# A change to a kernel

A Trainium2 kernel in Tile. Each change is traced through the code before it is run; then its result is given, and at the end why.

## The inputs

From the reference program:

~~~python
D_MODEL = 2048
BATCH = 1
SEQ = 256
DEPTH = 1
GRID_W = 64
CTX_LEN = 256
RWKV_HEADS = 16
RWKV_HEAD_DIM = 64
RWKV_DIM = RWKV_HEADS * RWKV_HEAD_DIM
DECAY_LORA = 96
AAA_LORA = 96
GATE_LORA = 256
RWKV_COLS = 3 * RWKV_DIM + 2 * DECAY_LORA + 2 * AAA_LORA + GATE_LORA
DIFF_HEADS = 8
DIFF_QK_DIM = 64
DIFF_V_DIM = 2 * DIFF_QK_DIM
DIFF_DIM = DIFF_HEADS * DIFF_V_DIM
DIFF_QK_COLS = DIFF_HEADS * 2 * DIFF_QK_DIM
DIFF_COLS = 2 * DIFF_QK_COLS + DIFF_DIM
DIFF_SCALE = DIFF_QK_DIM ** -0.5
ROPE_THETA = 10000.0
Q_BLOCK = 128
GATE_COLS = 2 * D_MODEL
N_IN = RWKV_COLS + DIFF_COLS + GATE_COLS
N_GROUPS = 4
EXPERTS_PER_GROUP = 8
N_EXPERTS = N_GROUPS * EXPERTS_PER_GROUP
TOP_K = 2
D_EXPERT = 512
MOE_BLOCK = 128
NORM_EPS = 1e-6
SUBLN_EPS = 1e-5
LNX_EPS = 64e-5
kernel_name = "hybrid_rwkv7_diffattn_hmoe_dit"
_first_inputs = setup_inputs
_narrow_inputs = setup_inputs
~~~

The reference program's inputs, by name, type and shape:

~~~text
x: float32 [1, 256, 2048]
c: float32 [1, 2048]
ctx: float32 [1, 256, 2048]
c_ctx: float32 [2048]
ada_w: float32 [1, 2048, 12288]
ada_b: float32 [1, 12288]
norm1_g: float32 [1, 2048]
norm2_g: float32 [1, 2048]
w_in: float32 [1, 2048, 10880]
shift_mu: float32 [1, 3712]
rwkv_w0: float32 [1, 2, 1024]
rwkv_w2: float32 [1, 2, 96, 1024]
rwkv_a0: float32 [1, 2, 1024]
rwkv_a2: float32 [1, 2, 96, 1024]
rwkv_g2: float32 [1, 256, 1024]
rwkv_k_k: float32 [1, 1024]
rwkv_k_a: float32 [1, 1024]
rwkv_r_k: float32 [1, 16, 64]
rwkv_lnx_g: float32 [1, 1024]
rwkv_lnx_b: float32 [1, 1024]
qn_g: float32 [1, 64]
kn_g: float32 [1, 64]
diff_lambda: float32 [1, 4, 64]
subln_g: float32 [1, 128]
w_pa: float32 [1, 1024, 2048]
w_pb: float32 [1, 1024, 2048]
w_out: float32 [1, 2048, 2048]
router_g_w: float32 [1, 2048, 4]
router_g_b: float32 [1, 4]
router_e_w: float32 [1, 2048, 32]
router_e_b: float32 [1, 32]
exp_w1: float32 [1, 32, 2048, 512]
exp_w3: float32 [1, 32, 2048, 512]
exp_w2: float32 [1, 32, 512, 2048]
~~~

## The kernel

This version passes the check below. Parts that the changes do not touch are left out, as marked.

~~~python
import math
from contextlib import ExitStack
import numpy as np
import concourse.bass as bass
import concourse.tile as tile
from concourse import mybir
F32 = mybir.dt.float32
F32R = mybir.dt.float32r
I32 = mybir.dt.int32
AF = mybir.ActivationFunctionType
ALU = mybir.AluOpType
AX = mybir.AxisListType
PSUM = bass.MemoryType.PSUM
DRAM = bass.MemoryType.DRAM
P = 128
D = 2048
KT = 16
T = 256
TT = 512
O_DIFF = 3712
O_GATE = 6784
C = 64
H2 = (slice(0, 64), slice(64, 128))
NC = 8
E = 32
FF = 512
SLOTS = 64
NS = [slice(c, c + 512) for c in range(0, D, 512)]
KC = 2
RAW, RAWB = 12, 8
SPL = 4
RAW0, LOOK0 = 5, 8
BLOCKS = [(0, 512), (512, 512), (1024, 512), (1536, 256), (1792, 256)]
ADA0 = 4
ADA = 192
ADAV = 6
WB = 8
PP = {}
# ... lines 39 to 43 left out
NPP = _o
CST = {}
# ... lines 46 to 50 left out
NCST = _o
# ... lines 52 to 55 left out
    def put(n, v):
        o, w = CST[n]
        c[:, o:o + w] = v
# ... lines 59 to 74 left out
def rope_tables():
    inv = (10000.0 ** (-np.arange(0, 32, 2, dtype=np.float32) / 32)).astype(np.float32)
    tok = np.arange(T)
    ang = np.stack([tok // 64, tok % 64], 1).astype(np.float32)[:, :, None] * inv
    cs, sn = np.cos(ang), np.sin(ang)
    cs = np.stack([cs, cs], 2).reshape(T, 64)
    sn = np.stack([-sn, sn], 2).reshape(T, 64)
    t = [x.reshape(2, P, 64).transpose(1, 0, 2).reshape(P, 128) for x in (cs, sn)]
    return np.ascontiguousarray(np.concatenate(t, 1).astype(np.float32))
def pack_params(a):
    p = np.zeros((P, NPP), np.float32)
    def put(n, v):
        o, w = PP[n]
        p[:, o:o + w] = np.asarray(v).reshape(-1, P).T
# ... lines 89 to 101 left out
def fm_parts(w, kt, col, M):
    return [(w, k0, KC, col, 2 * M) for k0 in range(0, kt, KC)]
def tm_parts(col):
    return [("w_in", k0, KC, col, 256) for k0 in range(0, KT, KC)]
def first_parts(s, c, w):
    return [("ada_w", k0, 1024 // w, s * D + c, w) for k0 in range(0, KT, 1024 // w)]
def rest_parts(c):
    return [("ada_w", k, 1, c + h * 512, 512) for k in range(KT) for h in range(2)]
def wout_parts(c, w):
    return [("w_out", k0, 512 // w, c, w) for k0 in range(0, KT, 512 // w)]
# ... lines 112 to 130 left out
PARTS, NPARTS = all_parts()
def pack_parts(a):
    out = np.empty(NPARTS, np.float32)
    for (w, k0, nk, c, n), o in PARTS.items():
        b = np.asarray(a[w])[0, k0 * P:(k0 + nk) * P, c:c + n].reshape(nk, P, n)
        out[o:o + P * nk * n].reshape(P, nk, n)[:] = b.transpose(1, 0, 2)
    return out
def host_inputs(a):
    h = {k: np.ascontiguousarray(a[k]) for k in DIRECT}
    h["pp"] = pack_params(a)
    h["cst"] = constants()
    h["rope"] = rope_tables()
    h["wr"] = np.ascontiguousarray(np.concatenate([np.asarray(a["router_g_w"])[0], np.asarray(a["router_e_w"])[0]], 1))
    h["br"] = np.ascontiguousarray(np.concatenate([np.asarray(a["router_g_b"])[0], np.asarray(a["router_e_b"])[0]]))
    for n in ("exp_w1", "exp_w3"):
        h[n] = np.ascontiguousarray(np.asarray(a[n])[0].reshape(E, 4, 4, P, FF).transpose(0, 1, 3, 2, 4))
    h["exp_w2"] = np.ascontiguousarray(np.asarray(a["exp_w2"])[0].reshape(E, 4, P, 4, 512).transpose(0, 3, 2, 1, 4))
    h["ws"] = pack_parts(a)
    return h
DIRECT = ["x", "ctx", "ada_b", "norm2_g", "rwkv_w2", "rwkv_a2", "rwkv_g2", "qn_g", "kn_g", "diff_lambda"]
def f32(ap):
    return ap.bitcast(F32)
class Body:
    def __init__(self, tc, I, out, dbg=None, stop=None):
        self.tc, self.nc, self.I, self.out = tc, tc.nc, I, out
        self.dbg = dbg or {}
        self.stop = stop
        with ExitStack() as es:
            self.es = es
            self.run()
    def pool(self, name, bufs=1, space=None, es=None, side=None):
        kw = {} if space is None else {"space": space}
        if side is not None:
            kw["side"] = side
        if space != DRAM:
            kw["reuse_waits"] = "tile"
        return (es or self.es).enter_context(self.tc.tile_pool(name=name, bufs=bufs, **kw))
    def tap(self, name, ap):
        if name in self.dbg:
            self.nc.sync.dma_start(self.dbg[name], ap)
    def run(self):
        nc, I = self.nc, self.I
# ... lines 173 to 176 left out
        self.sh2c = cp.tile([P, KT], F32, name="sh2c")
        self.B = {}
        for n, v in (("one", 1.0), ("mhalf", -0.5), ("e12", 1e-12), ("e6", 1e-6), ("e5", 1e-5), ("lnx", 64e-5)):
            self.B[n] = cp.tile([P, 1], F32, name="c_" + n)
            nc.vector.memset(self.B[n], v)
        self.scr = self.pool("scratch", space=DRAM)
        self.mod = self.scr.tile([4, D], F32, name="mod")
# ... lines 184 to 190 left out
    def consts(self, pool, a, b):
        t = pool.tile([P, b - a], F32, name=f"cst{a}")
        self.nc.sync.dma_start(t, self.I["cst"][:, a:b])
        self.K.update({n: t[:, o - a:o - a + w] for n, (o, w) in CST.items() if a <= o < b})
    def mixer(self, es):
        nc, I = self.nc, self.I
        hxx = self.pool("hxx", es=es)
        self.place = {n: [hxx.tile([P, 8, T], F32R, name=f"x{n}{i}") for i in range(2)] for n in "dr"}
# ... lines 199 to 201 left out
        self.pp = self.cp.tile([P, NPP], F32, name="pp")
# ... lines 203 to 206 left out
        self.yr = self.scr.tile([P, 6, T], F32, name="yr")
        self.yd = self.scr.tile([P, 8, T], F32, name="yd")
        self.nyr = 0
        self.gate = [self.scr.tile([P, T], F32, name=f"gate_{i}") for i in range(32)]
        self.plan()
        with ExitStack() as es1:
            esc, est, esq = ExitStack(), ExitStack(), ExitStack()
            hxc = self.pool("hxc", es=esc, side="right")
            ch = hxc.tile([P, KT, T], F32R, name="ch")
            cl = hxc.tile([P, KT, T], F32R, name="cl")
# ... lines 217 to 251 left out
    def plan(self):
        win = "w_in"
        S = []
        self.lora, self.kvr = [], {}
        self.dq, self.dk, self.dv = [], [], []
        def mark(name):
            return [(None, False, name, 0.0)]
        def tm(off, toks, dst, g, place=None):
            return self.tm_steps(win, O_DIFF + off + g * 256, toks, dst, ("dq", "dk", "dv")[off // 1024] + str(g), place)
        def fm(f, names):
            return self.fm_steps(win, KT, f * P, P, names, lambda acc: self.spill(acc, f, len(names)))
        cx, xc = (2, 3), (2, 3, 0, 1)
        first = [tm(1024, xc, self.dk, g, 2 * g) for g in range(3)]
# ... lines 265 to 272 left out
        A = tm(1024, xc, self.dk, 3)
# ... lines 274 to 284 left out
        B = []
# ... lines 286 to 297 left out
        self.back = self.stream()
    def spread(self, a, b):
        out, n, t, total = [], 0, 0.0, sum(s[3] for s in a)
        for s in a:
            out.append(s)
            t += s[3]
            while n * total < t * len(b) - 1e-3:
                out.append(b[n])
                n += 1
        return out
    def stream(self):
# ... lines 309 to 313 left out
        for src, split, fn, _ in self.steps:
# ... lines 315 to 320 left out
            while len(raw) < min(max(at, early) + RAW, len(wanted)) and (len(raw) >= early or self.free):
# ... lines 322 to 327 left out
                if len(raw) >= early:
                    t = self.wp.tile(shape, F32, tag="raw", name="raw", bufs=RAWB)
                else:
                    used.append(self.free.pop(0))
                    if used[-1] is None:
                        t = self.sp.tile(shape, F32, tag="raw", name="raw", bufs=RAW0)
# ... lines 334 to 337 left out
            while len(parts) < min(at + (LOOK0 if at < early else SPL), len(raw)):
# ... lines 339 to 342 left out
                if wanted[len(parts) - 1][1]:
                    parts[-1] = [self.wp.tile(list(t.shape), F32R, tag=n, name=n, bufs=SPL) for n in ("whi", "wlo")]
# ... lines 345 to 350 left out
    def step(self):
        w = next(self.back)
        if isinstance(w, str):
            self.done.add(w)
            if w in ("hx", "ctx", "rw", "end"):
                self.at = w
        return w
    def until(self, mark):
        while mark not in self.done:
            assert self.at is None
            self.step()
        self.at = None
    def fill(self, us):
        self.credit += us
        while self.credit > 0 and self.at is None:
            w = self.step()
            if not isinstance(w, str):
                self.credit -= w
        if self.at is not None:
            self.credit = 0.0
    def interleave(self, fore, scale):
        while True:
            try:
                w = next(fore)
            except StopIteration as e:
                return e.value
            if isinstance(w, str):
                while w not in self.done:
                    assert self.at is None
                    self.fill(0.5)
            else:
                self.fill(w * scale)
    def fm_steps(self, w, kt, col, M, names, finish, begin=None):
        nc = self.nc
        np_ = len(names)
        acc = []
        def fn(k0, hi, lo):
            if k0 == 0:
                if begin is not None:
                    begin()
                if np_ == 2:
                    acc.extend(self.psa.tile([P, 512], F32, tag="acc", name="acc") for _ in range(2))
                else:
                    bank = self.psa.tile([P, 512], F32, tag="acc", name="acc")
# ... lines 395 to 416 left out
    def tm_steps(self, w, col, toks, dst, name, place=None):
        nc = self.nc
        acc = []
        def fn(k0, hi, lo):
            if k0 == 0:
                acc.extend(self.psa.tile([P, 512], F32, tag="acc", name="acc") for _ in range(len(toks) // 2))
# ... lines 423 to 437 left out
            if k0 + KC == KT:
                out = self.scr.tile([P, len(toks), 256], F32, name=name)
# ... lines 440 to 449 left out
    def part(self, x):
        n = x[2] * x[4]
        return self.I["ws"][PARTS[x]:PARTS[x] + P * n].rearrange("(p k n) -> p k n", p=P, k=x[2])
    def after(self, m, last):
        self.tc.add_manual_dep(m.ins, last.ins.name, mybir.DependencyInfo(mybir.DependencyClass.NoSync,
                                                                          mybir.DependencyReason.DATA), reason="order")
    def evac(self):
        return self.wp.tile([P, 256], F32, tag="ev", name="ev", bufs=2)
    def shifted(self, acc, M, names, idx, n):
        for j, a in enumerate(acc):
            i = idx + j
            yield self.shift(a, M, self.S[names + "_h"][:M, i:i + 1], self.S[names + "_1"][:M, i:i + 1], n)
    def spill(self, acc, f, n):
        for j, o in enumerate(self.shifted(acc, P, "mu", f, n)):
            d = self.scr.tile([P, n * T], F32, name=f"kvr{f + j}")
            self.nc.sync.dma_start(d, o.rearrange("p s t -> p (s t)"))
            self.kvr[f + j] = d
    def low_rank(self, acc, p):
        for o in self.shifted(acc, 96, "mul", p * 2, 2):
            if p == 0:
                self.sigmoid(o[:96], o[:96], scale=-2.0)
                self.nc.vector.tensor_scalar(o[:96], o[:96], 2.0, -1.0, ALU.mult, ALU.add)
            d = self.scr.tile([96, TT], F32, name=f"lora{len(self.lora)}")
            self.nc.sync.dma_start(d, o[:96].rearrange("p s t -> p (s t)"))
            self.lora.append(d)
    def gate_low(self, acc):
        self.dg = self.scr.tile([P, 2, T], F32, name="dg")
        for j, o in enumerate(self.shifted(acc, P, "mug", 0, 1)):
            self.sigmoid(o, o)
            self.nc.sync.dma_start(self.dg[:, j, :], o[:, 0, :])
    def gates(self, acc, f):
        for j, a in enumerate(acc):
            ev = self.evac()
            self.sigmoid(a, ev)
            self.nc.sync.dma_start(self.gate[f + j], ev)
    def ada_rest(self):
        nc, I = self.nc, self.I
        steps = []
        for s in range(8):
            bank = []
            c0 = 4096 + s * 1024
            def fn(raw, k, h, bank=bank, c0=c0, s=s):
                end = k == KT - 1 and h == 1
                if k == 0 and h == 0:
                    bank.append(self.psd.tile([P, 256], F32, tag="ada", name="ada"))
                    if s < ADAV:
                        bank.append(self.sh.tile([P, 4, 256], F32, tag="ada", name="ada"))
# ... lines 497 to 512 left out
                if end:
# ... lines 514 to 518 left out
                    if s // 2 == 1:
                        pt = self.ps.tile([P, 512], F32, tag="ps", name="pt")
# ... lines 521 to 532 left out
    def ada_first(self, c, w):
        n = 1024 // w
        steps = []
        for s in range(2):
            bank = []
            def fn(raw, k0, s=s, bank=bank):
                if k0 == 0:
                    bank.append(self.ps.tile([P, 512], F32, tag="ps", name="ada")[:, 0:w])
                for k in range(k0, k0 + n):
                    j = slice(k % 4 * 32, k % 4 * 32 + 32)
                    self.nc.tensor.matmul(bank[0][j, :], self.cs[:, k, :], raw[:, k - k0, :], start=(k < 4), stop=(k >= KT - 4),
                                          tile_position=(0, j.start))
                yield 0.5
                if k0 + n == KT:
                    if s == 0 and c == 0:
                        self.tokens()
                    self.modulate(c // P, w // P, s, bank[0])
# ... lines 550 to 552 left out
    def startup(self):
        nc, I, V, cp, sp = self.nc, self.I, self.V, self.cp, self.sp
        self.xt = xt = sp.tile([P, 4, D], F32, name="xt")
# ... lines 556 to 558 left out
        self.cs = cs = cp.tile([P, KT, 32], F32, name="cs")
        nc.gpsimd.memset(cs, 0.0)
        for r, n in enumerate(("c", "cc")):
            u = sp.tile([P, KT], F32, tag="u", name="u", bufs=2)
            self.sigmoid(V[n], u)
            nc.vector.tensor_tensor(cs[:, :, r], u, V[n], ALU.mult)
        self.xn = xn = sp.tile([P, KT, TT], F32, name="xn")
        for i in range(4):
            ss = sp.tile([P, 1], F32, tag="ss", name="ss", bufs=4)
            nc.scalar.activation(xn[:, 4 * i:4 * i + 4, :], xt[:, i, :].rearrange("p (a b) -> p a b", a=4), AF.Square,
                                 accum_out=ss)
            rs = sp.tile([P, 1], F32, tag="rs", name="rs", bufs=4)
            self.rsqrt_exact(ss, rs, 1.0 / D, self.B["e6"], sp)
            nc.vector.tensor_scalar(xt[:, i, :], xt[:, i, :], rs, None, ALU.mult)
        self.ms = sp.tile([P, 2, KT, 2], F32, name="ms")
    def tokens(self):
        nc = self.nc
        for k in range(KT):
            pt = self.psa.tile([P, 512], F32, tag="acc", name="pt")
            for i in range(4):
                nc.tensor.transpose(pt[:, i * P:(i + 1) * P], self.xt[:, i, k * P:(k + 1) * P], self.ident)
            if k % 2:
                nc.vector.tensor_copy(self.xn[:, k, :], pt)
            else:
                nc.scalar.copy(self.xn[:, k, :], pt)
        self.free += [self.xt[:, i, j:j + 1024] for i in range(4) for j in range(0, D, 1024)]
    def modulate(self, k0, n, s, bank):
        nc, V, xn = self.nc, self.V, self.xn
        row = self.sp.tile([P, 512], F32, tag="row", name="row", bufs=2)[:, 0:n * P]
        nc.scalar.copy(row, bank)
        pt = self.ps.tile([P, 512], F32, tag="ps", name="pt")[:, 0:n * P]
# ... lines 590 to 608 left out
    def half(self, n):
        def fn(raw, i, m):
            hi, lo = self.place[n]
            self.split(raw, hi[:, i:i + m], lo[:, i:i + m])
            yield 0.0
        def src(i, m):
            return self.yd[:, i:i + m] if n == "d" else self.yr[:, i:i + m] if self.nyr >= i + m else None
        return [(lambda i=i: src(i, 2), False, lambda raw, i=i: fn(raw, i, 2), 0.0) for i in range(0, 8 if n == "d" else 6, 2)]
    def merge_steps(self, f, b):
        nc = self.nc
        g = []
        def begin():
            for j in range(2):
                g.append([])
                for c in range(b, 2):
                    t = self.mp.tile([P, T], F32, tag=f"g{c}", name=f"g{c}", bufs=2)
                    nc.sync.dma_start(t, self.gate[c * KT + f + j])
                    g[j].append(t)
        def finish(acc):
            for j in range(2):
                t = g[j][0]
                nc.vector.tensor_tensor(t, t, acc[j], ALU.mult)
                if b == 1:
                    nc.sync.dma_start(self.gate[KT + f + j], t)
                else:
                    nc.vector.tensor_tensor(t, t, g[j][1], ALU.add)
                    self.split(t, *self.mixed(f + j))
        return self.fm_steps(("w_pa", "w_pb")[b], 8, f * P, P, "rd"[b], finish, begin)
    def mixed(self, k):
        return [a[k % 8] for a in self.hl["d" if k < 8 else "m"]]
    def merge(self):
        nc, I = self.nc, self.I
        self.xp = self.pool("xres", side="right")
        self.xr = self.xp.tile([P, 2, D], F32, name="xr")
        self.xa = self.xp.tile([P, 2, D], F32, name="xa")
# ... lines 644 to 647 left out
        with ExitStack() as es:
# ... lines 649 to 652 left out
            t = [mx.tile([P, 8, T], F32R, name=n) for n in ("mxh", "mxl")]
# ... lines 654 to 659 left out
    def wout_steps(self):
        nc = self.nc
        S = []
        rb = [None]
        blocks = [(0, 512), (512, 512), (1024, 512), (1536, 256), (1792, 256)]
        for n, (c0, wd) in enumerate(blocks):
# ... lines 666 to 668 left out
            def fn(k0, hi, lo, n=n, ns=ns, acc=acc, g=g, wd=wd, kn=kn, end=end):
                if k0 == 0:
                    acc.extend(self.psa.tile([P, 512], F32, tag="acc", name="acc")[:, 0:wd] for _ in range(2))
                    g.extend(self.mq.tile([P, 512], F32, tag=t, name=t)[:, 0:wd] for t in ("gt1", "sc2", "g2"))
# ... lines 673 to 688 left out
                if k0 + kn == KT:
                    for i in range(2):
                        for r, x in ((g[2], self.xa), (g[0], self.xr))[1 - end:]:
                            t = self.mq.tile([P, 512], F32, tag="t", name="t", bufs=2)[:, 0:wd]
# ... lines 693 to 703 left out
    def router_inputs(self):
        nc, I, mp = self.nc, self.I, self.mq
        self.ss = mp.tile([P, 2, 5], F32, name="ss")
        self.wr = mp.tile([P, KT, 36], F32, name="wr")
        nc.sync.dma_start(self.wr, I["wr"].rearrange("(k p) n -> p k n", p=P))
        brt = mp.tile([36, 1], F32, name="brt")
        nc.sync.dma_start(brt, I["br"].unsqueeze(1))
        self.pl = self.psl.tile([P, 512], F32, tag="pl", name="pl")
        pt = self.ps.tile([P, 512], F32, tag="ps", name="pt")
        for k in range(KT):
            nc.tensor.matmul(pt[0:36, 0:1], self.wr[:, k, :], self.sh2c[:, k:k + 1], start=(k == 0), stop=(k == KT - 1))
        lc = mp.tile([36, P], F32, name="lc")
        nc.vector.tensor_scalar(lc, self.K["ones"][0:36], pt[0:36, 0:1], brt, ALU.mult, ALU.add)
        nc.tensor.transpose(pt[:, 128:164], lc, self.ident[0:36, 0:36])
        self.lcs = mp.tile([P, 36], F32, name="lcs")
        nc.vector.tensor_copy(self.lcs, pt[:, 128:164])
    def router_block(self, c0, wd, last):
        nc = self.nc
        hts = []
        for k in range(0, wd, T):
            pt = self.ps.tile([P, 512], F32, tag="ps", name="pt")
# ... lines 725 to 728 left out
            hts.append(self.mq.tile([P, 2, T], F32, tag="ht", name="ht", bufs=2))
# ... lines 730 to 736 left out
        if last:
            lt = self.mq.tile([36, T], F32, name="lt")
            nc.scalar.copy(lt, self.pl[0:36, 0:T])
            self.pt = self.ps.tile([P, 512], F32, tag="ps", name="pt")
# ... lines 741 to 747 left out
    def router_last(self, c0, wd):
        nc = self.nc
        for i in range(2):
            pt = self.ps.tile([P, 512], F32, tag="ps", name="pt")[:, 0:wd]
            for k in range(0, wd, P):
                nc.tensor.transpose(pt[:, k:k + P], self.xa[:, i, c0 + k:c0 + k + P], self.ident)
            ht = self.mq.tile([P, 512], F32, tag="ht", name="ht", bufs=2)[:, 0:wd]
# ... lines 755 to 761 left out
    def router_outputs(self):
        nc, mp = self.nc, self.mq
        self.rs = self.xp.tile([P, 2], F32, name="rs2")
        self.lg = self.xp.tile([P, 2, 36], F32, name="lg")
        ss = mp.tile([P, 2], F32, name="ssum")
        nc.vector.tensor_reduce(ss, self.ss, AX.X, ALU.add)
        self.rsqrt_exact(ss, self.rs, 1.0 / D, self.B["e6"], mp)
        for i in range(2):
            nc.vector.scalar_tensor_tensor(self.lg[:, i], self.pt[:, i * 36:i * 36 + 36], self.rs[:, i:i + 1], self.lcs,
                                           ALU.mult, ALU.add)
    def derived(self):
        nc, V, cp = self.nc, self.V, self.cp
        self.S = {}
        def der(name, src, mul, add):
            w = PP[src][1]
            t = cp.tile([P, w], F32, name="d_" + name)
            nc.vector.tensor_scalar(t, V[src], mul, add, ALU.mult, ALU.add)
            self.S[name] = t
# ... lines 780 to 786 left out
        self.zb = cp.tile([1, TT], mybir.dt.bfloat16, name="zb")
        nc.vector.memset(self.zb, 0.0)
        t = cp.tile([P, P], F32, name="bmean")
        nc.vector.tensor_scalar_mul(t, self.K["bones"], 1.0 / 64)
        self.bmean = t
    def sigmoid(self, src, dst, scale=-1.0, nbias=0.0, post=None):
        nc = self.nc
        n = dst.shape[0]
        nc.scalar.activation(dst, src, AF.Exp, scale=scale, bias=nbias)
        nc.vector.tensor_scalar_min(dst, dst, 1e30)
        nc.scalar.activation(dst, dst, AF.Ln, bias=self.B["one"][:n])
        nc.scalar.activation(dst, dst, AF.Exp, scale=-1.0, bias=0.0 if post is None else post[:n])
    def rsqrt(self, src, dst, scale, eps):
        nc = self.nc
        n = dst.shape[0]
        nc.scalar.activation(dst, src, AF.Ln, scale=scale, bias=eps[:n])
        nc.scalar.activation(dst, dst, AF.Exp, scale=-0.5)
    def rsqrt_exact(self, src, dst, scale, eps, pool):
        nc = self.nc
        self.rsqrt(src, dst, scale, eps)
        t = pool.tile(list(dst.shape), F32, tag="nwt", name="nwt", bufs=2)
        u = pool.tile(list(dst.shape), F32, tag="nwu", name="nwu", bufs=2)
        nc.vector.tensor_scalar(t, src, scale, eps, ALU.mult, ALU.add)
        nc.vector.tensor_tensor(u, dst, dst, ALU.mult)
        nc.vector.tensor_tensor(t, t, u, ALU.mult)
        nc.vector.tensor_scalar(t, t, -0.5, 1.5, ALU.mult, ALU.add)
        nc.vector.tensor_tensor(dst, dst, t, ALU.mult)
    def split(self, src, hi, lo, eng=None):
        self.nc.scalar.copy(hi, src)
        (eng or self.nc.vector).tensor_tensor(lo, src, f32(hi), ALU.subtract)
    def shift(self, acc, M, mu_h, mu_1, n):
        nc = self.nc
        pad = self.sh.tile([P, n, 258], F32, tag="pad", name="pad")
        nc.gpsimd.memset(pad[:M, :n, 0:1], 0.0)
        nc.gpsimd.memset(pad[:M, :n, 257:258], 0.0)
        src = acc[:M, :n * T].rearrange("p (s t) -> p s t", s=n)
        nc.scalar.copy(pad[:M, :n, 1:257], src)
        nb = self.sh.tile([P, n, T], F32, tag="nb", name="nb")
        nc.gpsimd.tensor_tensor(nb[:M, :n, :], pad[:M, :n, 0:256], pad[:M, :n, 2:258], ALU.add)
        out = self.sh.tile([P, n, T], F32, tag="own", name="own")
# ... lines 827 to 829 left out
    def rwkv_all(self, st):
        nc, tail = self.nc, iter(())
        for q in range(4):
            for w in self.within(st[0]):
                yield w * (0.8408 if q < 3 else 0.0)
            yield from self.braid(self.within(st[1]), tail, q)
            nxt = yield from self.deltas(st, q)
            tail = self.tail(st, q)
            st = nxt
        yield "x"
        yield from tail
    def feats(self, q):
        self.ce = self.rwt("ce", [P, 2, 2, NC], 2)
        a = yield from self.feat(2 * q)
        b = yield from self.feat(2 * q + 1)
        return a, b
    def braid(self, a, b, q):
        live = [a, b]
        while live:
            for g in list(live):
                w = next(g, None)
                if w is None:
                    live.remove(g)
                else:
                    yield w if isinstance(w, str) else w * (0.77 if q < 3 else 1.2705) * (1.0 if len(live) == 1 else 0.5)
    def feat(self, hp):
        nc, I, S, V, K = self.nc, self.I, self.S, self.V, self.K
        pst, tl = self.pst, self.rwt
# ... lines 858 to 863 left out
        for base, nm, n in ((8, "k", TT), (16, "v", TT), (0, "r", T)):
# ... lines 865 to 868 left out
        nc.scalar.activation(sq, k, AF.Square, scale=col(V["kk"]))
# ... lines 870 to 944 left out
    def within(self, st):
        nc, K = self.nc, self.K
        pst, tl = self.pst, self.rwt
        o, kq, pr = st["o"], st["kq"], st["pr"]
        st["A"] = A = self.rb.tile([P, 2, NC, 2, C], F32, tag=f"A{o}", name="A")
        st["M"] = M = self.rb.tile([P, 2, 4, 2, C], F32, tag=f"M{o}", name="M")
        if o == 0:
            self.dg16 = self.rb.tile([P, 2, 16, 32], F32, tag="s", name="diag")
        for d in range(2):
            n = "0" if d == 0 else str(1 + o)
            bd = self.rb.tile([P, 2 * NC, P], F32, tag=f"vu{d}", name="bd")
# ... lines 956 to 982 left out
        st["kt"] = kt = self.rb.tile([P, 2 * NC, P], F32, tag=f"kt{o}", name="kt")
# ... lines 984 to 992 left out
    def values(self, st):
        nc, pst = self.nc, self.pst
        o, v, A = st["o"], st["v"], st["A"]
        vs, us = H2[o], H2[1 - o]
        st["vu"] = vu = self.rb.tile([P, 2 * NC, P], F32, tag=f"vu{o}", name="vu")
# ... lines 998 to 1017 left out
    def deltas(self, st, q):
        nc, K = self.nc, self.K
        pst, tl, ident = self.pst, self.rwt, self.ident
        def side():
            for s in st:
                yield from self.values(s)
# ... lines 1024 to 1033 left out
        def ahead(n):
            for _ in range(n):
                try:
                    w = next(fe)
                except StopIteration as e:
                    if e.value is not None:
                        nxt[0] = e.value
                    return
                if isinstance(w, str):
                    yield w
        py = self.psx.tile([P, 512], F32, tag="py", name="py")
        nc.tensor.matmul(py, self.zb[:, 0:P], self.zb, start=True, stop=False)
        state = self.rb.tile([P, 2, 2, 2, C], F32, tag="s", name="state")
# ... lines 1047 to 1121 left out
        nc, I, V, K = self.nc, self.I, self.V, self.K
        pst, tl = self.pst, self.rwt
# ... lines 1124 to 1143 left out
        pg = pst("pg")
# ... lines 1145 to 1163 left out
    def rows(self, o, i):
        return slice((1 - o) * 64 + 32 * i, (1 - o) * 64 + 32 * i + 32)
    def inverse(self, As):
        nc, tl, pst = self.nc, self.rwt, self.pst
        NB = 2 * NC * 2
# ... lines 1169 to 1183 left out
        ZT = H = tl("ZT", [P, NB, 32], tag="b3")
        nc.vector.transpose(ZT.rearrange("p n s -> p s n"), z)
        Z = self.rb.tile([P, NB, 32], F32, tag="s", name="Z")
# ... lines 1187 to 1208 left out
    def pst(self, name):
        return self.ps.tile([P, 512], F32, tag="ps", name=name)
    def rwt(self, name, shape, bufs=1, tag=None):
        return self.rw.tile(shape, F32, tag=tag or name, name=name, bufs=bufs)
    def diff(self):
        nc, I, K = self.nc, self.I, self.K
        df = self.df
        pst = self.pst
        def tl(name, shape, bufs=1, tag=None):
            return df.tile(shape, F32, tag=tag or name, name=name, bufs=bufs)
# ... lines 1219 to 1354 left out
    def route(self, lg, tl):
        nc, K = self.nc, self.K
        V = nc.vector
        g, e = lg[:, :, 0:4], lg[:, :, 4:36]
        gm = tl("gm", [P, 2])
        V.tensor_reduce(gm, g, AX.X, ALU.max)
        u = tl("u", [P, 2, 4])
        for a in range(2):
            V.scalar_tensor_tensor(u[:, a], g[:, a], gm[:, a:a + 1], K["rev"][:, 4:8], ALU.is_equal, ALU.mult)
        x = tl("x", [P, 2])
        V.tensor_reduce(x, u, AX.X, ALU.max)
        og = tl("og", [P, 2, 4])
        V.tensor_tensor(og, u, x.unsqueeze(2).to_broadcast([P, 2, 4]), ALU.is_equal)
# ... lines 1368 to 1371 left out
        es = tl("es", [P, 2, 8])
        V.tensor_reduce(es, em.rearrange("p a g x -> p a x g"), AX.X, ALU.add)
        c = tl("c", [P, 2, 8, 16])
        for a in range(2):
# ... lines 1376 to 1380 left out
            V.tensor_tensor(c[:, a, :, 8:16], c[:, a, :, 8:16], K["before"].rearrange("p (j k) -> p j k", j=8), ALU.mult)
        rank = tl("rank", [P, 2, 8])
        V.tensor_reduce(rank, c, AX.X, ALU.add)
        s8 = tl("s8", [P, 2, 8])
        V.tensor_scalar(s8, rank, 1.5, None, ALU.is_lt)
        S = tl("S", [P, 2, E])
        def spread(src, dst):
            for a in range(2):
                V.tensor_tensor(dst[:, a].rearrange("p (g x) -> p g x", g=4), src[:, a].unsqueeze(1).to_broadcast([P, 4, 8]),
                                og[:, a].unsqueeze(2).to_broadcast([P, 4, 8]), ALU.mult)
        spread(s8, S)
        def gates():
            ge = tl("ge", [P, 2, 4])
            V.tensor_tensor(ge, g, gm.unsqueeze(2).to_broadcast([P, 2, 4]), ALU.subtract)
            nc.scalar.activation(ge, ge, AF.Exp)
            oh = [tl(f"oh{i}", [P, 2, 8]) for i in range(2)]
            for i in range(2):
                V.tensor_scalar(oh[i], rank, float(i), None, ALU.is_equal)
            m = [tl(f"m{i}", [P, 2]) for i in range(2)]
            V.tensor_reduce(m[0], es, AX.X, ALU.max)
            t8 = tl("t8", [P, 2, 8])
            V.tensor_tensor(t8, oh[1], es, ALU.mult)
            V.tensor_reduce(m[1], t8, AX.X, ALU.add)
            w = tl("w", [P, 2, 2])
            V.tensor_tensor(w[:, :, 1], m[1], m[0], ALU.subtract)
            nc.scalar.activation(w[:, :, 1], w[:, :, 1], AF.Exp)
            pg = tl("pg", [P, 2])
            V.tensor_reduce(pg, ge, AX.X, ALU.add)
            V.reciprocal(pg, pg)
            V.tensor_scalar_add(w[:, :, 0], w[:, :, 1], 1.0)
            V.reciprocal(w[:, :, 0], w[:, :, 0])
            V.tensor_tensor(w[:, :, 0], w[:, :, 0], pg, ALU.mult)
            V.tensor_tensor(w[:, :, 1], w[:, :, 1], w[:, :, 0], ALU.mult)
            g8 = tl("g8", [P, 2, 8])
            V.tensor_tensor(g8, oh[0], w[:, :, 0:1].to_broadcast([P, 2, 8]), ALU.mult)
            V.tensor_tensor(t8, oh[1], w[:, :, 1:2].to_broadcast([P, 2, 8]), ALU.mult)
            V.tensor_tensor(g8, g8, t8, ALU.add)
            G = tl("G", [P, 2, E])
            spread(g8, G)
            return G
        return S, gates
    def moe(self, es):
        nc, I, K, sh2c = self.nc, self.I, self.K, self.sh2c
        mo = self.pool("mo", es=es)
        ps = self.pool("mps", 2, PSUM, es=es)
        def tl(name, shape, bufs=1, tag=None, dt=F32):
            return mo.tile(shape, dt, tag=tag or name, name=name, bufs=bufs)
        def pst(tag, bufs=2):
            return ps.tile([P, 512], F32, tag=tag, name="p" + tag, bufs=bufs)
        xr, xa = self.xr, self.xa
        rp = lambda n, s: tl("r_" + n, s)
        for n in ("d0", "d1", "r0", "r1"):
            tl(n, [P, 4, 512])
        wx = tl("acc", [P, 2, 4, 512])
        for n in range(1, 4):
            tl(f"w{n}", [P, 4, 512])
        S0, gates = self.route(self.lg, rp)
        slots = ["w"] * WB + ["r0", "r1", "w3", "d0", "d1", "w1", "w2"]
        first = slots + [wx[:, 0], wx[:, 1], "hg"]
        R = tl("R", [P, 2, E])
        for i in range(2):
            pr = pst("t")
            if i:
                nc.tensor.matmul(pr[:, 0:E], K["ones"], S0[:, 0, :], start=True, stop=False)
            nc.tensor.matmul(pr[:, 0:E], K["ltri"], S0[:, i, :], start=(i == 0), stop=True)
            nc.vector.scalar_tensor_tensor(R[:, i, :], pr[:, 0:E], 1.0, S0[:, i, :], ALU.add, ALU.mult)
        def chosen(e0):
            pe = tl("pe", [P, 2, P], 2)
            for i in range(2):
                for e in range(2):
                    nc.vector.tensor_scalar(pe[:, i, e * 64:e * 64 + 64], K["iota1"][:, 0:SLOTS], R[:, i, e0 + e:e0 + e + 1],
                                            self.rs[:, i:i + 1], ALU.is_equal, ALU.mult)
            return pe
        pe = chosen(0)
        G = gates()
        self.tap("G", G)
        chunks, prev = [0], [None]
        def weights(src):
            n = chunks[0]
            chunks[0] += 1
            c = first[n] if n < len(first) else slots[(n - len(first)) % len(slots)]
            if c == "w":
                c = self.ring.tile([P, 4, 512], F32, tag="w", name="w", bufs=WB)
            elif isinstance(c, str):
                c = tl(c, [P, 4, 512], 2 if c == "hg" else 1)
            m = nc.sync.dma_start(c, src)
            if 0 < n < len(first):
                self.after(m, prev[0])
            prev[0] = m
            return c
        def gather(pe, hg, k4):
            p = pst("t")
            for k in range(4):
                for i in range(2):
                    nc.tensor.matmul(p[:, k * P:(k + 1) * P], xa[:, i, (k4 + k) * P:(k4 + k + 1) * P], pe[:, i, :],
                                     start=(i == 0), stop=(i == 1))
            nc.vector.tensor_tensor(hg[:, k4:k4 + 4, :], p.rearrange("p (k s) -> p k s", k=4),
                                    sh2c[:, k4:k4 + 4].unsqueeze(2).to_broadcast([P, 4, P]), ALU.add)
        def scatter(pg):
            pt = pst("t")
            for i in range(2):
                nc.tensor.transpose(pt[:, i * P:(i + 1) * P], pg[:, i, :], self.ident)
            pgT = tl("pgT", [P, T])
            nc.scalar.copy(pgT, pt[:, 0:T])
            return pgT
        def hidden(a1, a3):
            hm = tl("hm", [P, FF], 2)
            nc.scalar.activation(hm, a1, AF.Silu)
            nc.vector.tensor_tensor(hm, hm, a3, ALU.mult)
            pt = pst("t")
            for f in range(4):
                nc.tensor.transpose(pt[:, f * P:(f + 1) * P], hm[:, f * P:(f + 1) * P], self.ident)
            hT = tl("hT", [P, 4, P], 2)
            nc.scalar.copy(hT, pt.rearrange("p (f s) -> p f s", f=4))
            return hT
        def gate2():
            gt2 = tl("gt2", [P, D], 2, tag="hg")
            nc.sync.dma_start(gt2, self.mod[3:4, :].to_broadcast([P, D]))
            return gt2
        def gated(src, gt2, i, ns):
            t = tl("t", [P, 512], 2, tag="hm")[:, 0:ns.stop - ns.start]
            nc.vector.tensor_tensor(t, src, gt2[:, ns], ALU.mult)
            nc.vector.tensor_tensor(xr[:, i, ns], xr[:, i, ns], t, ALU.add)
        def store(i, ns):
            nc.sync.dma_start(self.out[0, i * P:(i + 1) * P, ns], xr[:, i, ns])
        for pi in range(E // 2):
            e0, last = pi * 2, pi == E // 2 - 1
            pg = tl("pg", [P, 2, P], 2)
            for i in range(2):
                for e in range(2):
                    nc.vector.tensor_scalar(pg[:, i, e * 64:e * 64 + 64], K["iota1"][:, 0:SLOTS], R[:, i, e0 + e:e0 + e + 1],
                                            G[:, i, e0 + e:e0 + e + 1], ALU.is_equal, ALU.mult)
            hg = tl("hg", [P, KT, P], 2)
            act = []
            for nm in ("exp_w1", "exp_w3"):
                a = pst("a")
                for k4 in range(0, KT, 4):
                    if nm == "exp_w1":
                        gather(pe, hg, k4)
                    w = [weights(I[nm][e0 + e, k4 // 4])
                         for e in range(2)]
                    for k in range(4):
                        for e in range(2):
                            es_ = slice(e * 64, e * 64 + 64)
                            nc.tensor.matmul(a[es_, :], hg[:, k4 + k, es_], w[e][:, k, :], start=(k4 + k == 0),
                                             stop=(k4 + k == KT - 1), tile_position=(0, e * 64))
                act.append(a)
                if last and nm == "exp_w1":
                    gt2 = gate2()
                    for ns in NS:
                        for i in range(2):
                            gated(acc[:, i, ns], gt2, i, ns)
            if pi == 0:
                acc = tl("acc", [P, 2, D])
            if not last:
                pe = chosen(e0 + 2)
            pgT = scatter(pg)
            hT = hidden(*act)
            src = lambda e, ns: I["exp_w2"][e0 + e, ns.start // 512]
            ws = [[weights(src(e, ns)) for e in range(2)] for ns in NS] if last else []
            for n, ns in enumerate(NS):
                w = ws[n] if last else [weights(src(e, ns)) for e in range(2)]
                for hs in (slice(0, 256), slice(256, 512)) if last and n == 3 else (slice(0, 512),):
                    wd = hs.stop - hs.start
                    os = slice(ns.start + hs.start, ns.start + hs.stop)
                    o = pst("o")[:, 0:wd]
                    for f in range(4):
                        for e in range(2):
                            es_ = slice(e * 64, e * 64 + 64)
                            nc.tensor.matmul(o[es_, :], hT[:, f, es_], w[e][:, f, hs], start=(f == 0), stop=(f == 3),
                                             tile_position=(0, e * 64))
                    ob = tl("ob", [P, 512], 2)[:, 0:wd]
                    nc.scalar.copy(ob, o)
                    for i in range(2):
                        y = pst("y")[:, 0:wd]
                        nc.tensor.matmul(y, pgT[:, i * P:(i + 1) * P], ob, start=True, stop=True)
                        if pi == 0:
                            nc.vector.tensor_copy(acc[:, i, os], y)
                        elif last:
                            gated(y, gt2, i, os)
                            store(i, os)
                        else:
                            nc.vector.tensor_tensor(acc[:, i, os], acc[:, i, os], y, ALU.add)
# ... lines 1564 to 1566 left out
        most = tl("most", [P, 1])
        nc.vector.tensor_reduce(most, pc[:, 0:E], AX.X, ALU.max)
        mosti = tl("mosti", [P, 1], dt=I32)
        nc.vector.tensor_copy(mosti, most)
        most = nc.values_load(mosti[0:1, 0:1], min_val=0, max_val=T)
        with self.tc.If(most > SLOTS):
            nc.vector.memset(acc, 0.0)
            with self.tc.For_i(0, E, 1) as e:
                rc = tl("rc", [P, 2, 1])
                gc = tl("gc", [P, 2, 1])
                nc.vector.tensor_copy(rc, R[:, :, bass.ds(e, 1)])
                nc.vector.tensor_copy(gc, G[:, :, bass.ds(e, 1)])
                for b in range(2):
                    pe = tl("pe", [P, 2, P], 2)
                    pg = tl("pg", [P, 2, P], 2)
                    nc.vector.tensor_scalar_add(rc, rc, -float(SLOTS if b == 0 else P))
                    for i in range(2):
                        nc.vector.tensor_tensor(pe[:, i], K["iota1"], rc[:, i].to_broadcast([P, P]), ALU.is_equal)
                        nc.vector.tensor_tensor(pg[:, i], pe[:, i], gc[:, i].to_broadcast([P, P]), ALU.mult)
                        nc.vector.tensor_scalar(pe[:, i], pe[:, i], self.rs[:, i:i + 1], None, ALU.mult)
                    hg = tl("hg", [P, KT, P], 2)
                    for k4 in range(0, KT, 4):
                        gather(pe, hg, k4)
                    act = []
                    for nm in ("exp_w1", "exp_w3"):
                        a = pst("a")
                        for k4 in range(0, KT, 4):
                            c = weights(I[nm][bass.ds(e, 1), k4 // 4].rearrange("o p k f -> p (o k) f"))
                            for k in range(4):
                                nc.tensor.matmul(a, hg[:, k4 + k, :], c[:, k, :], start=(k4 + k == 0),
                                                 stop=(k4 + k == KT - 1))
                        act.append(a)
                    pgT = scatter(pg)
                    hT = hidden(*act)
                    for n in range(4):
                        ns = slice(n * 512, n * 512 + 512)
                        o = pst("o")
                        c = weights(I["exp_w2"][bass.ds(e, 1), n].rearrange("o p f n -> p (o f) n"))
                        for f in range(4):
                            nc.tensor.matmul(o, hT[:, f, :], c[:, f, :], start=(f == 0), stop=(f == 3))
                        ob = tl("ob", [P, 512], 2)
                        nc.scalar.copy(ob, o)
                        for i in range(2):
                            y = pst("y")
                            nc.tensor.matmul(y, pgT[:, i * P:(i + 1) * P], ob, start=True, stop=True)
                            nc.vector.tensor_tensor(acc[:, i, ns], acc[:, i, ns], y, ALU.add)
            gt2 = gate2()
            for ns in NS:
                for i in range(2):
                    gated(acc[:, i, ns], gt2, i, ns)
                    store(i, ns)
def kernel(**inputs):
    import concourse.bacc as bacc
# ... lines 1620 to 1623 left out
    for k, a in arrays.items():
        feed[f"in_{k}_dram"] = a
        ins[k] = nc.dram_tensor(f"in_{k}_dram", a.shape, mybir.dt.from_np(a.dtype), kind="ExternalInput").ap()
    out = nc.dram_tensor("out_0_dram", (1, T, D), F32, kind="ExternalOutput").ap()
# ... lines 1628 to 1632 left out
~~~

## The check

Each version is built for the chip and then run in the instruction-level simulator with its race detector on. The run must end, and the outputs must be finite and agree with the reference within bounds. A version can fail by a data race, a semaphore race, a deadlock, NaN or inf, wrong values, a read of memory that it has not written, or a refusal by the build. The simulator fills memory that was never written with NaN and refuses most reads of bytes that still belong to an earlier tile. Tile gives a tile its slot at its first write; tiles of one tag take their slots in the order in which the code first writes them, while other ready work may be reordered; a deadlock over slots is found when the kernel is built.

## Change 1, to the kernel above

~~~diff
--- before.py
+++ after.py
@@ -1451,7 +1451,8 @@
                     nc.vector.tensor_scalar(pe[:, i, e * 64:e * 64 + 64], K["iota1"][:, 0:SLOTS], R[:, i, e0 + e:e0 + e + 1],
                                             self.rs[:, i:i + 1], ALU.is_equal, ALU.mult)
             return pe
-        pe = chosen(0)
+        pe0 = chosen(0)
+        pe1 = chosen(2)
         G = gates()
         self.tap("G", G)
         chunks, prev = [0], [None]
@@ -1476,17 +1477,17 @@
                                      start=(i == 0), stop=(i == 1))
             nc.vector.tensor_tensor(hg[:, k4:k4 + 4, :], p.rearrange("p (k s) -> p k s", k=4),
                                     sh2c[:, k4:k4 + 4].unsqueeze(2).to_broadcast([P, 4, P]), ALU.add)
-        def scatter(pg):
+        def gates_of(pg):
             pt = pst("t")
             for i in range(2):
                 nc.tensor.transpose(pt[:, i * P:(i + 1) * P], pg[:, i, :], self.ident)
-            pgT = tl("pgT", [P, T])
-            nc.scalar.copy(pgT, pt[:, 0:T])
-            return pgT
-        def hidden(a1, a3):
+            return pt[:, 0:T]
+        def product(a1, a3):
             hm = tl("hm", [P, FF], 2)
             nc.scalar.activation(hm, a1, AF.Silu)
             nc.vector.tensor_tensor(hm, hm, a3, ALU.mult)
+            return hm
+        def turned(hm):
             pt = pst("t")
             for f in range(4):
                 nc.tensor.transpose(pt[:, f * P:(f + 1) * P], hm[:, f * P:(f + 1) * P], self.ident)
@@ -1503,22 +1504,29 @@
             nc.vector.tensor_tensor(xr[:, i, ns], xr[:, i, ns], t, ALU.add)
         def store(i, ns):
             nc.sync.dma_start(self.out[0, i * P:(i + 1) * P, ns], xr[:, i, ns])
-        for pi in range(E // 2):
-            e0, last = pi * 2, pi == E // 2 - 1
+        def gate_places(e0):
             pg = tl("pg", [P, 2, P], 2)
             for i in range(2):
                 for e in range(2):
                     nc.vector.tensor_scalar(pg[:, i, e * 64:e * 64 + 64], K["iota1"][:, 0:SLOTS], R[:, i, e0 + e:e0 + e + 1],
                                             G[:, i, e0 + e:e0 + e + 1], ALU.is_equal, ALU.mult)
-            hg = tl("hg", [P, KT, P], 2)
+            return pg
+        order = ExitStack()
+        order.enter_context(self.tc.manual_schedule(engines={mybir.EngineType.PE}))
+        hg = tl("hg", [P, KT, P], 2)
+        gt2 = acc = None
+        for pi in range(E // 2):
+            e0, last = pi * 2, pi == E // 2 - 1
             act = []
+            if not last:
+                pe = chosen(e0 + 2) if pi else pe1
+            pg = gate_places(e0)
             for nm in ("exp_w1", "exp_w3"):
                 a = pst("a")
                 for k4 in range(0, KT, 4):
-                    if nm == "exp_w1":
-                        gather(pe, hg, k4)
-                    w = [weights(I[nm][e0 + e, k4 // 4])
-                         for e in range(2)]
+                    if pi == 0 and nm == "exp_w1":
+                        gather(pe0, hg, k4)
+                    w = [weights(I[nm][e0 + e, k4 // 4]) for e in range(2)]
                     for k in range(4):
                         for e in range(2):
                             es_ = slice(e * 64, e * 64 + 64)
@@ -1532,35 +1540,61 @@
                             gated(acc[:, i, ns], gt2, i, ns)
             if pi == 0:
                 acc = tl("acc", [P, 2, D])
+            hm = product(*act)
+            pt = gates_of(pg)
+            one = tl("one", [P, T], dt=F32R)
+            nc.vector.tensor_scalar(one, pt, 0.0, None, ALU.is_gt)
+            gc = tl("gc1", [P, 1], 2)
+            nc.vector.tensor_reduce(gc, pt, AX.X, ALU.add)
             if not last:
-                pe = chosen(e0 + 2)
-            pgT = scatter(pg)
-            hT = hidden(*act)
+                hg = tl("hg", [P, KT, P], 2)
+                gather(pe, hg, 0)
+            hT = turned(hm)
+            for k4 in range(4, KT, 4) if not last else ():
+                gather(pe, hg, k4)
             src = lambda e, ns: I["exp_w2"][e0 + e, ns.start // 512]
-            ws = [[weights(src(e, ns)) for e in range(2)] for ns in NS] if last else []
-            for n, ns in enumerate(NS):
-                w = ws[n] if last else [weights(src(e, ns)) for e in range(2)]
-                for hs in (slice(0, 256), slice(256, 512)) if last and n == 3 else (slice(0, 512),):
-                    wd = hs.stop - hs.start
-                    os = slice(ns.start + hs.start, ns.start + hs.stop)
-                    o = pst("o")[:, 0:wd]
-                    for f in range(4):
-                        for e in range(2):
-                            es_ = slice(e * 64, e * 64 + 64)
-                            nc.tensor.matmul(o[es_, :], hT[:, f, es_], w[e][:, f, hs], start=(f == 0), stop=(f == 3),
-                                             tile_position=(0, e * 64))
-                    ob = tl("ob", [P, 512], 2)[:, 0:wd]
-                    nc.scalar.copy(ob, o)
-                    for i in range(2):
-                        y = pst("y")[:, 0:wd]
-                        nc.tensor.matmul(y, pgT[:, i * P:(i + 1) * P], ob, start=True, stop=True)
-                        if pi == 0:
-                            nc.vector.tensor_copy(acc[:, i, os], y)
-                        elif last:
-                            gated(y, gt2, i, os)
-                            store(i, os)
-                        else:
-                            nc.vector.tensor_tensor(acc[:, i, os], acc[:, i, os], y, ALU.add)
+            def down(w, hs, n):
+                wd = hs.stop - hs.start
+                o = pst("o", 4)[:, 0:wd]
+                for f in range(4):
+                    for e in range(2):
+                        es_ = slice(e * 64, e * 64 + 64)
+                        nc.tensor.matmul(o[es_, :], hT[:, f, es_], w[e][:, f, hs], start=(f == 0), stop=(f == 3),
+                                         tile_position=(0, e * 64))
+                oh, ol = (tl(t, [P, 512], 4, dt=F32R)[:, 0:wd] for t in ("oh", "ol"))
+                nc.scalar.activation(oh, o, AF.Copy, scale=gc)
+                nc.vector.scalar_tensor_tensor(ol, o, gc, f32(oh), ALU.mult, ALU.subtract)
+                return oh, ol, slice(n * 512 + hs.start, n * 512 + hs.stop)
+            def back(oh, ol, os):
+                wd = os.stop - os.start
+                for i in range(2):
+                    y = pst("t")[:, 0:wd]
+                    for h, o in enumerate((oh, ol)):
+                        nc.tensor.matmul(y, one[:, i * P:(i + 1) * P], o, start=(h == 0), stop=(h == 1))
+                    if pi == 0:
+                        nc.vector.tensor_copy(acc[:, i, os], y)
+                    elif last:
+                        gated(y, gt2, i, os)
+                        store(i, os)
+                    else:
+                        nc.vector.tensor_tensor(acc[:, i, os], acc[:, i, os], y, ALU.add)
+            if not last:
+                outs = []
+                for n, ns in enumerate(NS):
+                    outs.append(down([weights(src(e, ns)) for e in range(2)], slice(0, 512), n))
+                for o in outs:
+                    back(*o)
+            else:
+                ws = [[weights(src(e, ns)) for e in range(2)] for ns in NS]
+                held = None
+                for n in range(4):
+                    for hs in (slice(0, 256), slice(256, 512)) if n == 3 else (slice(0, 512),):
+                        o = down(ws[n], hs, n)
+                        if held:
+                            back(*held)
+                        held = o
+                back(*held)
+        order.close()
         pc = pst("t")
         for i in range(2):
             nc.tensor.matmul(pc[:, 0:E], K["ones"], S0[:, i, :], start=(i == 0), stop=(i == 1))
@@ -1596,18 +1630,19 @@
                                 nc.tensor.matmul(a, hg[:, k4 + k, :], c[:, k, :], start=(k4 + k == 0),
                                                  stop=(k4 + k == KT - 1))
                         act.append(a)
-                    pgT = scatter(pg)
-                    hT = hidden(*act)
+                    pgT = tl("pgT", [P, T], tag="hm", bufs=2)
+                    nc.scalar.copy(pgT, gates_of(pg))
+                    hT = turned(product(*act))
                     for n in range(4):
                         ns = slice(n * 512, n * 512 + 512)
-                        o = pst("o")
+                        o = pst("o", 4)
                         c = weights(I["exp_w2"][bass.ds(e, 1), n].rearrange("o p f n -> p (o f) n"))
                         for f in range(4):
                             nc.tensor.matmul(o, hT[:, f, :], c[:, f, :], start=(f == 0), stop=(f == 3))
-                        ob = tl("ob", [P, 512], 2)
+                        ob = tl("ob", [P, 512], 4, tag="oh")
                         nc.scalar.copy(ob, o)
                         for i in range(2):
-                            y = pst("y")
+                            y = pst("t")
                             nc.tensor.matmul(y, pgT[:, i * P:(i + 1) * P], ob, start=True, stop=True)
                             nc.vector.tensor_tensor(acc[:, i, ns], acc[:, i, ns], y, ALU.add)
             gt2 = gate2()
~~~

### Trace

1. The diff, in order.
   - `pe0 = chosen(0)` and `pe1 = chosen(2)` fill both slots of tag `pe` before `gates()`.
   - `scatter` becomes `gates_of` (returns PSUM `pt[:, 0:T]`); `hidden` becomes `product` (tag `hm`) and `turned` (PSUM `t`, tag `hT`).
   - `gate_places` holds the old `pg` code. `manual_schedule` over PE wraps the pair loop. The first `hg` is made before the loop.
   - Each trip makes `one` (F32R, 1 slot) and `gc1` (2 slots), and gathers the next pair's `hg` early.
   - `down` uses PSUM `o` (4) and tags `oh`, `ol` (4 each, F32R); `back` uses PSUM `t`. Tags `y`, `ob` and the own slot of `pgT` go.
   - The overflow loop puts `pgT` on tag `hm` and `ob` on tag `oh`.

2. PSUM banks. The old tags were t 2 + a 2 + o 2 + y 2 = 8. The new ones are t 2 + a 2 + o 4 = 8, with `y` gone from the overflow loop too. Eight 2 KiB banks exist, so this fits.

3. SBUF. Is there room? Tag growth is `oh` 8 KiB + `ol` 8 KiB + `one` 1 KiB, less `ob` 4 KiB and `pgT` 1 KiB: 12 KiB net, plus the tiny `gc1`. Printed large tiles: d0, d1, r0, r1 32; acc 16; w1 to w3 24; hg 16; pe and pg 4; hm 4; hT 4; oh and ol 16; one 1: 117 KiB. Ring `w` 64 and xr, xa 32 bring 213 KiB. The Trainium skill's SBUF page gives 224 KiB active and about 208 after descriptor scratch. The old figure by the same sum is 201 KiB, to which routing tiles (about 2.5 KiB) and constants are added. That likely passes 208 already, so the scratch setting or some lifetimes may lie in left-out lines. The total cannot be formed; a space refusal stays open as a possibility, not a finding.

4. The algebra. `pt[slot, token]` holds the gate where the token sits in the slot. R is 0 for unchosen tokens and `iota1` is matched from the ranks starting at 1, so each slot has at most one token. Hence the row sum `gc` is that gate, and `one` is 1 at that token. `y = one.T @ (o * gc)` equals the old `pgT.T @ o`. A gate that underflows to 0 contributes 0 either way. An empty slot has gc = 0 and finite `o` from the shift `sh2c`, so it gives 0.

5. Precision. `oh` is the F32R rounding of `o * gc`; `ol` is `o * gc - f32(oh)`, rounded again. `one` is exact in F32R. Two products, `start=(h == 0)` and `stop=(h == 1)`, restore nearly full fp32. The start matmul opens a fresh accumulation in its own bank, and no other group shares the bank meanwhile.

6. Operands. `activation(oh, o, AF.Copy, scale=gc)`: the Trainium skill's ScalarE page allows a per-partition scale operand and PSUM input. `scalar_tensor_tensor(ol, o, gc, f32(oh), ...)` has one PSUM tensor, one SBUF tensor and a pointer scalar, all starting at partition 0, within the rule of one PSUM tensor input. `tensor_scalar(one, pt, ...)` and `tensor_reduce(gc, pt, ...)` each read one PSUM tensor. The F32R matmul operands are both written as F32R tiles by ScalarE or VectorE. No GpSimd access to PSUM appears.

7. Tag `pe`. Trip 0 gathers `pe0` for pair 0, then `pe1` for pair 1. Trip 1 writes `chosen(4)` into the slot freed by trip 0's first gathers. Trip 14 writes `chosen(30)`; trip 15 writes none. Each `hg` belongs to the right pair.

8. Tag `hg` with two slots under fixed PE order: does chunk 17 close a cycle? Chunks 0 to 7 are w1, 8 to 15 w3, 16 to 23 w2. Chunk 15 is `wx[:, 0]`, 16 is `wx[:, 1]`, 17 takes `hg`. Write order is hg0 (A), hg1 (B), chunk 17. Chunk 17 needs A, released by trip 0's w3 matmuls, which need only chunks up to 15. hg1's gather precedes `down` on PE and needs no chunk 16 or 17. Trip 1's new `hg` needs A again, read last by trip 0's `down` n=0, earlier on PE. In trip 15 no new `hg` is made, so `gt2` takes the slot of pair 14. No cycle.

9. Tag `acc`. `tensor_copy(acc, y)` in trip 0 waits for both `wx` halves: chunk 15 read by w3, chunk 16 by `down` n=0. All four downs precede the backs, so the wait is met.

10. Tag `oh`/`ol` and PSUM `o`. A middle trip makes four downs, then four backs: four slots exactly. The next trip's downs wait on earlier backs. In the last trip there are five downs; the fifth comes after `back` 0, 1 and 2, so slot 0 is free. PSUM `o` is released by the ScalarE and VectorE reads alone.

11. PSUM `t` with two slots. Trip order is gates_of, gather 0, turned, gathers 4, 8, 12, then eight `y`. Every reader waits only on earlier PE work: `one` (single slot) on the previous trip's backs, the `hg` write on step 8, `hT` on the downs two trips back, `y` on `acc` or on `gt2`. PSUM `a` is freed by `product`, whose `hm` slots are freed by earlier transposes or `gated` adds. The fixed PE order therefore stalls on nothing later in itself.

12. Does Tile order the double reads? `one` and `gc` both read `pt` on VectorE; `ol` reads `oh`, so ScalarE precedes VectorE on bank `o`. Tile also serialises same-bank pairs of engines and generates the semaphores.

13. Overflow block. Per half-trip `pgT` and `hm` occupy the two `hm` slots; `pgT` lives through the last `y`, `hm` dies at `turned`, so the next pair follows. `ob` uses four F32 slots of equal size under `oh`. Python's `gc` is rebound there, but `down` is not called again.

14. Left out: whether `manual_schedule` behaves otherwise with PE work pending from earlier cannot be read from the printed lines; the Trainium skill does not say.

15. Weighing. No printed line yields a race, cycle, stale read or wrong value. The riskiest access is chunk 17 on the shared `hg` tag under fixed PE order, closed by hg0's last reader `nc.tensor.matmul(a[es_, :], hg[:, k4 + k, es_], ...)` preceding every use of that chunk. The remaining risk is the 12 KiB growth, whose limit is out of sight. The forecast is a pass.

Verdict before the run: it passes the check (chance of passing: 71 in 100).

### Result

The version was refused by the build.

~~~text
ValueError: Not enough space for pool "mo" with 119.90625 kb per partition, max_allocated=0 in MemoryType.SB. There was 109 kb per partition left
  Pool allocated at kernel.py:167
  line 1664, in kernel: Body(tc, ins, out)
  line 158, in __init__: with ExitStack() as es:
~~~

## Trying a fix

Pool "mo" asks for 119.90625 KiB per partition, and 109 were left. Its large tags sum to 117: d0, d1, r0, r1 32, w1 to w3 24, `acc` 16, `hg` 16, `pe` 2, `pg` 2, `hm` 4, `hT` 4, `one` 1, `oh` 8, `ol` 8. The change added 17 through `one` and four slots each of `oh` and `ol`, and removed 5 with `ob` and `pgT`; the old pool needed about 107.9. The line `tl(t, [P, 512], 4, dt=F32R)` sets it off, because four downs precede the first back. A repair must free at least 10.90625. Holding back by one down, as the last pair does, frees 8; one slot each for `hT` and `pg` frees 3. Dropping weight slots instead would shrink the stream's lookahead.

~~~diff
--- before.py
+++ after.py
@@ -1492,5 +1492,5 @@
             for f in range(4):
                 nc.tensor.transpose(pt[:, f * P:(f + 1) * P], hm[:, f * P:(f + 1) * P], self.ident)
-            hT = tl("hT", [P, 4, P], 2)
+            hT = tl("hT", [P, 4, P])
             nc.scalar.copy(hT, pt.rearrange("p (f s) -> p f s", f=4))
             return hT
@@ -1506,5 +1506,5 @@
             nc.sync.dma_start(self.out[0, i * P:(i + 1) * P, ns], xr[:, i, ns])
         def gate_places(e0):
-            pg = tl("pg", [P, 2, P], 2)
+            pg = tl("pg", [P, 2, P])
             for i in range(2):
                 for e in range(2):
@@ -1562,5 +1562,5 @@
                         nc.tensor.matmul(o[es_, :], hT[:, f, es_], w[e][:, f, hs], start=(f == 0), stop=(f == 3),
                                          tile_position=(0, e * 64))
-                oh, ol = (tl(t, [P, 512], 4, dt=F32R)[:, 0:wd] for t in ("oh", "ol"))
+                oh, ol = (tl(t, [P, 512], 2, dt=F32R)[:, 0:wd] for t in ("oh", "ol"))
                 nc.scalar.activation(oh, o, AF.Copy, scale=gc)
                 nc.vector.scalar_tensor_tensor(ol, o, gc, f32(oh), ALU.mult, ALU.subtract)
@@ -1579,20 +1579,14 @@
                     else:
                         nc.vector.tensor_tensor(acc[:, i, os], acc[:, i, os], y, ALU.add)
-            if not last:
-                outs = []
-                for n, ns in enumerate(NS):
-                    outs.append(down([weights(src(e, ns)) for e in range(2)], slice(0, 512), n))
-                for o in outs:
-                    back(*o)
-            else:
-                ws = [[weights(src(e, ns)) for e in range(2)] for ns in NS]
-                held = None
-                for n in range(4):
-                    for hs in (slice(0, 256), slice(256, 512)) if n == 3 else (slice(0, 512),):
-                        o = down(ws[n], hs, n)
-                        if held:
-                            back(*held)
-                        held = o
-                back(*held)
+            ws = [[weights(src(e, ns)) for e in range(2)] for ns in NS] if last else []
+            held = None
+            for n, ns in enumerate(NS):
+                w = ws[n] if last else [weights(src(e, ns)) for e in range(2)]
+                for hs in (slice(0, 256), slice(256, 512)) if last and n == 3 else (slice(0, 512),):
+                    o = down(w, hs, n)
+                    if held:
+                        back(*held)
+                    held = o
+            back(*held)
         order.close()
         pc = pst("t")
@@ -1613,5 +1607,5 @@
                 for b in range(2):
                     pe = tl("pe", [P, 2, P], 2)
-                    pg = tl("pg", [P, 2, P], 2)
+                    pg = tl("pg", [P, 2, P])
                     nc.vector.tensor_scalar_add(rc, rc, -float(SLOTS if b == 0 else P))
                     for i in range(2):
@@ -1640,5 +1634,5 @@
                         for f in range(4):
                             nc.tensor.matmul(o, hT[:, f, :], c[:, f, :], start=(f == 0), stop=(f == 3))
-                        ob = tl("ob", [P, 512], 4, tag="oh")
+                        ob = tl("ob", [P, 512], 2, tag="oh")
                         nc.scalar.copy(ob, o)
                         for i in range(2):
~~~

The pool falls by 11 KiB to 108.90625, which is 0.09375 below the 109 left. The order down 0, down 1, back 0, down 2 frees each `oh` and `ol` slot before its third use. `hT` waits only for the previous pair's downs, and `pg` for its transposes, all earlier on PE. In trip 0 both `wx` halves are read before back 0. The thin margin, and any scheduling fault that the size refusal hid, are the remaining risks. Chance of passing: 77 in 100.

The patched version passed the check.

The run confirms that `mo` now fits and that the split `oh` and `ol` products, the early gathers and the fixed PE order pass; it was not made on a chip. The patch cures the fault for the check. It gives up the four downs before the four backs, and the second slots of `hT` and `pg`. No hunk was tested alone, and the computed margin is only 0.09375 KiB.

## Why change 1 failed

The rule that decides the case comes from the message: a pool must fit in the space left, and every slot of every tag counts towards it, whether or not the order of use is sound. Before the change the lines were protected by little more than 1 KiB of spare room. `ob` had two slots and each `ob` was used up by its two products, so no pair held four results at once.

On a chip. The build refuses this version, so no program exists and nothing reaches a chip.

The trace in hindsight. Step 3 went wrong. It computed the 12 KiB growth correctly and reached 213 KiB with `w`, `xr` and `xa`, then set the total aside with "The total cannot be formed". The Trainium skill's SBUF page gives about 208 KiB usable, so the named tiles alone already exceeded it.

Its reason was that the old version "passes 208 already". That remark does not hold: 201 + 2.5 is 203.5, and `K["ones"]`, `K["ltri"]` and `K["iota1"]`, each used at 128 columns, add 1.5 KiB, while `cs`, `zb` and `bmean` are tiles of the pool `mconst`, which is closed before `mo` opens. So the passing version gives no reason to doubt about 208 as the limit of this build. The false step was to let that remark stand for room of unknown size instead of asking how much the passing kernel had left. An old total already near the nominal limit made 12 KiB of spare room unlikely.

Step 15 then named the growth as the remaining risk and still forecast a pass, because it weighed space below the ordering questions. The refusal tested none of those. The patched version keeps the PSUM tags of step 2, the products of step 5 and the `hg` order of step 8, and it passed. The order in step 10, with four slots each of `oh` and `ol`, was not run.

To carry over. When a change adds buffers to an SBUF pool, set the net growth against the room the passing version has left. If the passing version's live tiles already come to about the usable size the skill gives, forecast a space refusal for a net growth of several KiB rather than assume unseen slack.
